# A change to a kernel

A Trainium2 kernel in raw Bass. Each change is traced through the code before it is run; then its result is given, and at the end why.

## The inputs

From the reference program:

~~~python
D_MODEL = 1024
BATCH = 1
SEQ = 128
DEPTH = 2
DEC_BATCH = 1
DEC_SEQ = 512
PAST_LEN = 128
GRID_W = 64
N_MIXERS = 2
N_DA = (DEPTH + 1) // 2
N_ML = DEPTH // 2
DA_HEADS = 8
DA_DK = 64
DA_DV = 2 * DA_DK
DA_QK = DA_HEADS * 2 * DA_DK
DA_V = DA_HEADS * DA_DV
ML_HEADS = 4
ML_DK = D_MODEL // 2 // ML_HEADS
ML_DV = D_MODEL // ML_HEADS
ML_QK = ML_HEADS * ML_DK
ML_V = ML_HEADS * ML_DV
ML_GATES = 2 * 2 * ML_HEADS
ML_IN = 2 * ML_QK + 2 * ML_V + ML_GATES
ML_CHUNK = 64
CONV_W = 3
D_FF = 2816
Q_BLOCK = 128
ROPE_THETA = 10000.0
ALPHA = (2 * DEPTH) ** 0.25
BETA = (8 * DEPTH) ** -0.25
EPS = 1e-5
kernel_name = 'hybrid_diffattn_mlstm_dit_step'
~~~

The reference program's inputs, by name, type and shape:

~~~text
x_prompt: float32 [1, 128, 1024]
x_sample: float32 [1, 512, 1024]
c: float32 [1, 1024]
cache_k: float32 [1, 1, 128, 8, 2, 64]
cache_v: float32 [1, 1, 128, 8, 128]
state_C: float32 [1, 1, 2, 4, 128, 256]
state_n: float32 [1, 1, 2, 4, 128]
state_m: float32 [1, 1, 2, 4]
c_ctx: float32 [1024]
ada_w: float32 [2, 1024, 6144]
ada_b: float32 [2, 6144]
ln_g: float32 [2, 2, 1024]
ln_b: float32 [2, 2, 1024]
da_w_qkv: float32 [1, 1024, 3072]
da_lam: float32 [1, 4, 64]
da_subln: float32 [1, 128]
da_w_o: float32 [1, 1024, 1024]
ml_w_in: float32 [1, 1024, 3088]
ml_conv_w: float32 [1, 3, 1024]
ml_conv_b: float32 [1, 1024]
ml_b_gate: float32 [1, 16]
ml_norm_w: float32 [1, 4, 256]
ml_w_out: float32 [1, 1024, 1024]
ffn_w_up: float32 [2, 1024, 5632]
ffn_conv_w: float32 [2, 3, 5632]
ffn_conv_b: float32 [2, 5632]
ffn_w_down: float32 [2, 2816, 1024]
~~~

## The kernel

This version passes the check below. Parts that the changes do not touch are left out, as marked.

~~~python
import math
from contextlib import ExitStack
import numpy as np
import concourse.bass as bass
from concourse import mybir
F32 = mybir.dt.float32
F32R = mybir.dt.float32r
ALU = mybir.AluOpType
ACT = mybir.ActivationFunctionType
AX = mybir.AxisListType
P = 128
D = 1024
KT = D // P
CTX, LAT = 128, 512
PAST = 128
C0, L0 = 1, CTX + 2
TP = 644
# ... lines 18 to 21 left out
DA_HEADS, DK = 8, 64
ML_HEADS, MDK, MDV = 4, 128, 256
GRID_W = 64
DEPTH = 2
ALPHA = (2 * DEPTH) ** 0.25
EPS = 1e-5
LAM_INIT = 0.8 - 0.6 * math.exp(-0.3 * 0)
QSCALE = DK ** -0.5
KSCALE = MDK ** -0.5
# ... lines 31 to 37 stand in the diff
V_FCW = V_LNB + DEPTH * 2 * KT
V_FCB = V_FCW + DEPTH * 2 * 3 * 2 * GH
V_MCW = V_FCB + DEPTH * 2 * 2 * GH
V_MCB = V_MCW + 3 * KT
V_SUB = V_MCB + KT
V_MNW = V_SUB + 1
V_N0 = V_MNW + KT
V_M0 = V_N0 + 2 * ML_HEADS
V_BG = V_M0 + 2 * ML_HEADS
V_LAM = V_BG + 16
V_COND = V_LAM + 4 * DK
NV = V_COND + 2 * KT
# ... lines 50 to 61 left out
SPANS = ((C0, C0 + CTX, 0), (L0, L0 + LAT, 1))
def _turn_uses():
# ... lines 64 to 76 left out
    return {u: n for n, u in enumerate(order)}
# ... lines 78 to 82 left out
def _ml_uses():
# ... lines 84 to 97 left out
    return {u: n for n, u in enumerate(order)}
# ... lines 99 to 104 left out
ML_ORDER = [at for _, at in sorted((_ml_unit(what, h), 6 * h + c) for h in range(ML_HEADS)
                                   for c, what in enumerate(("q", "k", "v0", "v1", "o0", "o1")))]
GCOL = ((0, 4), (32, 12), (64, 0), (96, 8))
def hybrid_step(nc, a, o):
    ctx = ExitStack()
    with ctx:
        def sb(name, shape, dt=F32, scope=ctx):
            return scope.enter_context(nc.sbuf_tensor(name, shape, dt))
        def ps(name, shape, scope=ctx):
            return scope.enter_context(nc.psum_tensor(name, shape, F32))
        def sem(name):
            return ctx.enter_context(nc.semaphore(name))
        X = sb("X", [P, KT, TP])
        Hh = sb("Hh", [P, KT, TP], F32R)
        Hl = sb("Hl", [P, KT, TP], F32R)
# ... lines 120 to 122 left out
        vec = sb("vec", [P, NV])
        ident = sb("ident", [P, P])
        ones = sb("ones", [P, P])
        mean_w = sb("mean_w", [P, P])
        cond = sb("cond", [P, KT, 2])
        mods = sb("mods", [P, DEPTH * NMOD, 2])
        la = sb("la", [P, KT, 2])
        lb = sb("lb", [P, KT, 2])
# ... lines 131 to 138 left out
        h32 = [h32t[:, k, :] for k in range(2)]
        with ExitStack() as s:
            Gh = sb("Gh", [P, GH, TP], F32R, s)
            Gl = sb("Gl", [P, GH, TP], F32R, s)
            fus = [sb(f"fus{k}", [P, TP + 2], F32, s) for k in range(2)]
            fcv = [sb(f"fcv{k}", [P, TP], F32, s) for k in range(2)]
            fsg = sb("fsg", [P, TP], F32, s)
            fpr = sb("fpr", [P, TP], F32, s)
# ... lines 147 to 156 stand in the diff
            v32 = sb("v32", [P, TP], F32, s)
            Qh = [sb(f"Qh{k}", [P, TP], F32R, s) for k in range(2)]
            Ql = [sb(f"Ql{k}", [P, TP], F32R, s) for k in range(2)]
            KW = TP - 2 + PAST
            Kh = [sb(f"Kh{k}", [P, KW], F32R, s) for k in range(2)]
            Kl = [sb(f"Kl{k}", [P, KW], F32R, s) for k in range(2)]
            Vh = [sb(f"Vh{k}", [P, 6, P], F32R, s) for k in range(2)]
            Vl = [sb(f"Vl{k}", [P, 6, P], F32R, s) for k in range(2)]
# ... lines 165 to 208 left out
                wgl = sb("wgl", [P, KT, GROWS], F32R, g)
            hO = sb("hO", [P, 2, TP], F32, s)
            sig = sb("sig", [P, 2, TP], F32, s)
            hOt = [hO[:, k, :] for k in range(2)]
            gr = [O32m[0:GR, k, :] for k in range(6)]
        pj = [ps(f"pj{k}", [P, 2, 512]) for k in range(1)]
        with ExitStack() as s:
            pj.append(ps("pj1", [P, 2, 512], s))
# ... lines 217 to 223 stand in the diff
            psS = ps("psS", [P, 3 * 512], s)
            psT = ps("psT", [P, 2, 512], s)
            psO = ps("psO", [P, 512], s)
        with ExitStack() as s:
            mS = ps("mS", [P, 2, 512], s)
            mT = ps("mT", [P, 2, 512], s)
            mO = ps("mO", [P, 2, 512], s)
        vec_in, xin, const_in, perm_in, rope_in, ckv_in = (
            sem(n) for n in ("vec_in", "xin", "const_in", "perm_in", "rope_in", "ckv_in"))
        w_landed = [sem(f"w_landed{k}") for k in range(2)]
        w_hi, w_lo = sem("w_hi"), sem("w_lo")
        tile_done = sem("tile_done")
# ... lines 236 to 247 stand in the diff
            sem(n) for n in ("sx_ready", "mu_done", "musq_ready", "sq_ready", "ss_ready", "va_done", "var_ready", "rstd_ready",
                             "rstd_psum", "xn_ready"))
        conv_ready, silu_ready, prod_ready, g_hi, g_ready = (
            sem(n) for n in ("conv_ready", "silu_ready", "prod_ready", "g_hi", "g_ready"))
        out_done, y_ready = sem("out_done"), sem("y_ready")
        lam_prod, lam_exp = sem("lam_prod"), sem("lam_exp")
        sc_done, nmax_ready, exp_ready, att_ready = (sem(n) for n in ("sc_done", "nmax_ready", "exp_ready", "att_ready"))
        t_full, t_free = sem("t_full"), sem("t_free")
        at_hi = sem("at_hi")
        roped, qk_hi, qk_ready, v_hi = (sem(n) for n in ("roped", "qk_hi", "qk_ready", "v_hi"))
        kv_out = [sem("k_out"), sem("v_out")]
        ck_split, sc_part = sem("ck_split"), sem("sc_part")
        ckc_hi = sem("ckc_hi")
        o_full, o_free, osq_ready, onorm, rms_ready = (
            sem(n) for n in ("o_full", "o_free", "osq_ready", "onorm", "rms_ready"))
        (wg_in, wg_clear, tri_in, wgh_ready, wg_ready, g_done, g_copied, ax_ready, ln_ready, lf_ready, a_ready, gm_ready, gx_ready,
         gq_ready, ab_ready, mt_full, mt_free, ms_done, ma_ready, mk_ready, me_ready, mat_hi, mo_full, mo_free,
         msq_ready, mrstd, mconv, msilu, mq_hi, ml_split, mc_hi, c0_in, c0_split, mv_full, mv_hi, mv_lo, c_out, mout_done, sig_ready) = (
            sem(n) for n in (
# ... lines 267 to 273 left out
        def loop(eng, n, body):
            with eng.Fori(0, n) as i:
                body(i)
        @block.sync
        def _(sp):
            sp.dma_start(vec[:, :], a["vecs"]).then_inc(vec_in, 16)
            sp.dma_start(ident[:, :], a["mats"][:, 0]).then_inc(const_in, 16)
            def load(src, pair, k, width, first=False):
                if not first:
                    sp.wait_ge(w_lo, 2 * pair + k - 1)
                sp.dma_start(wraw[k][:, 0:width], src).then_inc(w_landed[k], 16)
            def load_mod():
                w = a["w_ada"]
                for u in range(AS):
                    sp.dma_start(awr[u][:, :, :].rearrange("p a n -> p (a n)"), w[u]).then_inc(aw_landed[u], 16)
# ... lines 289 to 295 stand in the diff
            def load_run(w, base, n, width, at=0):
                def body(i):
                    for k in range(2):
                        load(w[bass.ds(2 * i + k + at, 1)].rearrange("a p n -> p (a n)"), base // 2 + i, k, width)
                loop(sp, n // 2, body)
            load_mod()
            sp.dma_start(perm[:, :], a["mats"][:, 1]).then_inc(perm_in, 16)
            sp.dma_start(rope[:, :, :], a["rope"]).then_inc(rope_in, 16)
# ... lines 304 to 313 left out
            sp.dma_start(wgf[:, :, :], a["w_gate"]).then_inc(wg_in, 16)
            sp.dma_start(trm[:, :, :], a["mats"][:, 4:6]).then_inc(tri_in, 16)
            for v, at in enumerate(ML_ORDER):
# ... lines 317 to 319 left out
            sp.dma_start(o["state_n"], nst[:, :, :].rearrange("p d h -> p (d h)")).then_inc(out_done, 16)
            for d in range(2):
                sp.dma_start(o["state_m"][4 * d:4 * d + 4].rearrange("(a c) -> a c", c=1), mst[32 * d:32 * d + 4, :]).then_inc(out_done, 16)
            for j in range(KT):
                sp.wait_ge(y_ready, j + 1)
                sp.dma_start(o["yT"][:, j], X[:, j, :]).then_inc(out_done, 16)
            sp.wait_ge(out_done, 16 * (KT + 3))
            for w in range(2):
                sp.wait_ge(kv_out[w], 16 * DA_HEADS)
            sp.wait_ge(c_out, 32 * ML_HEADS)
        @block.gpsimd
        def _(pool):
            nc.gpsimd.memset(ones[:, :], 1.0)
            nc.gpsimd.memset(mean_w[:, :], 1.0 / D).then_inc(ones_ready, 1)
            def split_run(base, n, width):
                def body(i):
                    for k in range(2):
                        pool.wait_ge(w_hi, base + 2 * i + k + 1)
                        nc.gpsimd.tensor_tensor(wlo[k][:, 0:width], wraw[k][:, 0:width],
                                                whi[k][:, 0:width].bitcast(F32), ALU.subtract).then_inc(w_lo, 1)
# ... lines 340 to 349 left out
            def output_lo(src, h_inst):
                def body(j):
                    pool.wait_ge(h_hi, KT * h_inst + j + 1)
                    lo, x, hi = (t[:, bass.ds(j, 1), :].rearrange("p a t -> p (a t)") for t in (Hl, src, Hh))
                    nc.gpsimd.tensor_tensor(lo, x, hi.bitcast(F32), ALU.subtract).then_inc(o_ready, 1)
                loop(pool, KT, body)
            def out_split(base, n, width, first):
                for i in range(first, KT):
                    k = i % 2
                    pool.wait_ge(w_hi, base + i + 1)
                    nc.gpsimd.tensor_tensor(wlo[k][:, 0:width], wraw[k][:, 0:width],
                                            whi[k][:, 0:width].bitcast(F32), ALU.subtract).then_inc(w_lo, 1)
# ... lines 362 to 365 left out
            def add_square(n, j):
                pool.wait_ge(sq_ready, KT * n + j + 1)
                if j == 1:
                    if n:
                        pool.wait_ge(va_done, n)
                    nc.gpsimd.tensor_tensor(ss[:, :], sqj[0][:, :], sqj[1][:, :], ALU.add).then_inc(ss_ready, 1)
                else:
                    pool.wait_ge(ss_ready, ADDS * n + j - 1)
                    nc.gpsimd.tensor_tensor(ss[:, :], ss[:, :], sqj[j % 2][:, :], ALU.add).then_inc(ss_ready, 1)
            def h_lo(inst):
                for j in range(KT):
                    pool.wait_ge(h_hi, KT * inst + j + 1)
                    nc.gpsimd.tensor_tensor(Hl[:, j, :], h32[j % 2][:, :], Hh[:, j, :].bitcast(F32), ALU.subtract).then_inc(h_ready, 1)
            def residual(j):
                nc.gpsimd.tensor_scalar(X[:, j, :], X[:, j, :], xa[:, j:j + 1], xb[:, j:j + 1], ALU.mult,
                                        ALU.add).then_inc(x_ready, 1)
            def split_one(v, width):
                pool.wait_ge(w_hi, v + 1)
                nc.gpsimd.tensor_tensor(wlo[v % 2][:, 0:width], wraw[v % 2][:, 0:width],
                                        whi[v % 2][:, 0:width].bitcast(F32), ALU.subtract).then_inc(w_lo, 1)
# ... lines 386 to 403 left out
        def _(pe):
            mm = nc.tensor.matmul
            def tile(pair, k, ks, n_k=KT, src=None, pairs=1, read=None):
                v = 2 * pair + k
                hi, lo = src or (Hh, Hl)
                out = pj[k if pairs == 2 else 0]
                if ks[0] == 0:
                    pe.wait_ge(w_lo, v + 1)
                    if read is None and (not isinstance(v, int) or v > 0):
# ... lines 413 to 415 left out
                for j in ks:
                    wh, wl = whi[k][:, j * P:(j + 1) * P], wlo[k][:, j * P:(j + 1) * P]
                    for n, (w, x) in enumerate(((wh, hi), (wh, lo), (wl, hi))):
                        for c in range(2):
                            last = mm(out[:, c, 0:HALF], w, x[:, j, c * HALF:(c + 1) * HALF],
                                      start=(j == 0 and n == 0), stop=(j == n_k - 1 and n == 2))
                if ks[-1] == n_k - 1:
                    last.then_inc(tile_done, 1)
            FULL = range(KT)
            def first_pair(pair, n_k, ready, base, src=None, reads=((), ())):
                for j in range(n_k):
                    pe.wait_ge(ready, base + j + 1)
                    for k in range(2):
# ... lines 429 to 434 stand in the diff
                        at = 4 * n + q
                        if isinstance(n, int):
# ... lines 437 to 443 stand in the diff
                        n = 2 * i + c
                        if not isinstance(i, int) or i > 0:
# ... lines 446 to 456 stand in the diff
                for i in range(3):
                    body(i)
                with pe.Fori(3, NA) as i:
                    body(i)
                turn_rows(2 * NA - 1, 1)
            def layer_norm_stats(n):
                pe.wait_ge(sx_ready, LAST * (n + 1))
                if n:
                    pe.wait_ge(rstd_psum, n)
                for c in range(2):
                    mm(st_mu[:, c, 0:HALF], mean_w[:, :], sx[:, c * HALF:(c + 1) * HALF], start=True, stop=False)
                pe.wait_ge(ss_ready, ADDS * (n + 1))
                for c in range(2):
                    mm(st_va[:, c, 0:HALF], mean_w[:, :], ss[:, c * HALF:(c + 1) * HALF], start=True, stop=False)
                pe.wait_ge(pj_added, 2 + KT * (RUNS[n] + 1))
                for c in range(2):
                    last = mm(st_mu[:, c, 0:HALF], mean_w[:, :], X[:, LAST, c * HALF:(c + 1) * HALF], start=False, stop=True)
                last.then_inc(mu_done, 1)
                pe.wait_ge(sq_ready, KT * (n + 1))
                for c in range(2):
                    last = mm(st_va[:, c, 0:HALF], mean_w[:, :], sqj[LAST % 2][:, c * HALF:(c + 1) * HALF], start=False, stop=True)
                last.then_inc(va_done, 1)
            def ffn(layer, base, h_inst):
                for half in range(2):
# ... lines 481 to 486 left out
                    if half == 0:
                        first_pair(b // 2, KT, h_ready, KT * h_inst)
                    else:
                        up(0)
                    with pe.Fori(1, GH) as i:
# ... lines 492 to 500 left out
                    with pe.Fori(1, KT // 2) as i:
                        down(i)
            pe.wait_ge(ones_ready, 1)
            modulation()
            def qkv(v, ks):
                tile(v // 2, v % 2, ks)
            def scores(h, st):
# ... lines 508 to 517 left out
                for at, k0, k1, m in spans:
# ... lines 519 to 521 left out
                    for n, (q, kk) in enumerate(((Qh, Kh), (Qh, Kl), (Ql, Kh))):
                        last = mm(psS[:, at:at + k1 - k0], q[par][r, q0:q0 + P], kk[par][r, k0:k1],
# ... lines 524 to 530 left out
            def turn(h, st):
# ... lines 532 to 534 left out
                for c in range(1 if st == 0 else 5):
                    last = nc.tensor.transpose(psT[:, :, :].rearrange("p a b -> p (a b)")[:, c * P:(c + 1) * P],
                                               pr[idx % 2][:, 0, c * P:(c + 1) * P], ident[:, :])
                last.then_inc(t_full, 1)
            def swap(which, n):
                pe.wait_ge(pj_copied, 3 * n + (1 if which == "q" else 2))
                t_wait(USE[which, n])
                src = h32[0] if which == "q" else h32[1]
                mm(psT[:, 0, :], perm[:, :], src[:, L0:L0 + LAT], start=True, stop=True).then_inc(t_full, 1)
            def values_ctx(h):
# ... lines 545 to 548 left out
                for n, (v_, t_) in enumerate(((Vh, Aph), (Vh, Apl), (Vl, Aph))):
                    last = mm(psO[:, 0:CTX], v_[par][:, 5, :], t_[:, :], start=(n == 0), stop=(n == 2))
                last.then_inc(o_full, 1)
            def values_lat(h):
# ... lines 553 to 555 left out
                for c in range(5):
                    for n, (v_, t_) in enumerate(((Vh, Ah), (Vh, Al), (Vl, Ah))):
                        last = mm(psO[:, :], v_[par][:, c, :], t_[:, c, :], start=(c == 0 and n == 0),
                                  stop=(c == 4 and n == 2))
                last.then_inc(o_full, 1)
            def rms(h):
                pe.wait_ge(osq_ready, h + 1)
                t_wait(USE["r", h])
                for c in range(2):
                    last = mm(psT[:, c, 0:HALF], ones[:, :], ss[:, c * HALF:(c + 1) * HALF], start=True, stop=True)
                last.then_inc(t_full, 1)
            def turn_v(h):
                pe.wait_ge(pj_copied, 3 * h + 3)
                t_wait(USE["v", h])
                for c in range(5):
                    col = L0 + c * P if c < 4 else C0
                    last = nc.tensor.transpose(psT[:, :, :].rearrange("p a b -> p (a b)")[:, c * P:(c + 1) * P],
                                               v32[:, col:col + P], ident[:, :])
# ... lines 574 to 629 left out
            pe.wait_ge(h_ready, KT)
# ... lines 631 to 672 left out
            def rows(h, d):
# ... lines 674 to 678 left out
                mm(flatT[:, LAT:LAT + P], pick_h, Ar[r, C0:C0 + CTX], start=True, stop=True).then_inc(mt_full, 1)
            def gate_tables():
# ... lines 681 to 687 left out
                nc.tensor.transpose(flatT[:, 64 * G_WS:64 * G_WS + GR], gr[1][:, C0:C0 + CTX], ident[0:GR, 0:GR]).then_inc(mt_full, 1)
# ... lines 689 to 717 left out
            def m_turn_k(h):
                m_wait(("k", h))
                nc.tensor.transpose(flatT[:, 0:P], h32[1][:, C0:C0 + CTX], ident[:, :]).then_inc(mt_full, 1)
            def m_values(h, part):
                pe.wait_ge(mt_free, MUSE["t", 5 * h + 2 * part] + 1)
# ... lines 723 to 726 left out
                if h + part > 0:
                    pe.wait_ge(mo_free, 3 * h + part)
# ... lines 729 to 753 left out
            def m_square_sum(h):
                pe.wait_ge(msq_ready, h + 1)
                m_wait(("s", h))
                for c in range(2):
                    for w, sq in enumerate((ss[:, c * HALF:(c + 1) * HALF], rs[:, c, :])):
                        last = mm(mT[:, c, 0:HALF], ones[:, :], sq, start=(w == 0), stop=(w == 1))
# ... lines 760 to 836 left out
            for j in range(KT):
                pe.wait_ge(h_ready, KT * 2 + j + 1)
# ... lines 839 to 850 left out
        def _(act):
            fn = nc.scalar.activation
            def split(pair, k, width=D, guard=True):
# ... lines 854 to 856 left out
                nc.scalar.copy(whi[k][:, 0:width], wraw[k][:, 0:width]).then_inc(w_hi, 1)
            def evac(pair, k, dst, pairs=1):
                act.wait_ge(tile_done, 2 * pair + k + 1)
                nc.scalar.copy(dst.rearrange("p (a b) -> p a b", a=2), pj[k if pairs == 2 else 0][:, :, 0:HALF]
                               ).then_inc(pj_copied, 1)
            def h_build(inst, n):
                for j in range(KT):
                    act.wait_ge(xn_ready, KT * n + j + 1)
                    if j >= 2:
                        act.wait_ge(h_ready, KT * (n + 1) + j - 1)
                    for t0, t1, m in SPANS:
                        fn(h32[j % 2][:, t0:t1], X[:, j, t0:t1], ACT.Identity, scale=la[:, j, m:m + 1], bias=lb[:, j, m:m + 1])
                    for t0, t1, m in SPANS:
                        last = fn(Hh[:, j, t0:t1], X[:, j, t0:t1], ACT.Identity, scale=la[:, j, m:m + 1], bias=lb[:, j, m:m + 1])
                    last.then_inc(h_hi, 1)
            def square(n, j):
# ... lines 873 to 875 left out
                fn(sqj[j % 2][:, :], X[:, j, :], ACT.Square).then_inc(sq_ready, 1)
            def layer_norm(n):
                nc.scalar.preload_act_table_set("natural_log_exp_and_others")
                act.wait_ge(mu_done, n + 1)
                fn(rs[:, :, :], st_mu[:, :, 0:HALF], ACT.Square).then_inc(musq_ready, 1)
                act.wait_ge(var_ready, n + 1)
                fn(rs[:, :, :].rearrange("p a b -> p (a b)"), sx[:, 0:TP], ACT.Ln)
                act.drain()
                fn(rs[:, :, :], rs[:, :, :], ACT.Exp, scale=-0.5).then_inc(rstd_ready, 1)
                act.drain()
                nc.scalar.copy(st_va[:, :, 0:HALF], rs[:, :, :]).then_inc(rstd_psum, 1)
# ... lines 887 to 901 left out
            def ffn(layer, base, last=False):
                for half in range(2):
                    b = base + half * (2 * GH + KT)
                    cnt = (2 * layer + half) * GH
                    def body(i, width=D):
                        if not isinstance(i, int) or cnt + i > 0:
# ... lines 908 to 913 left out
                        fn(fsg[:, :], fcv[0][:, :], ACT.Silu).then_inc(silu_ready, 1)
                        act.wait_ge(prod_ready, cnt + i + 1)
                        g = Gh[:, bass.ds(i, 1), :].rearrange("p a t -> p (a t)") if not isinstance(i, int) else Gh[:, i, :]
                        nc.scalar.copy(g, fpr[:, :]).then_inc(g_hi, 1)
                    body(0)
                    with act.Fori(1, GH - 1) as i:
                        body(i)
                    body(GH - 1, WMAX)
                    b += 2 * GH
                    if half:
                        acc_tiles(b, 2 * layer + 1, WMAX, 0 if last else D)
# ... lines 925 to 955 stand in the diff
                    act.wait_ge(ck_split, h)
                act.dma_start(ckv[:, 0, :], a["cache_kT"][h]).then_inc(ckv_in, 16)
                act.dma_start(ckv[:, 1, :], a["cache_v"][h]).then_inc(ckv_in, 16)
            def exps(h, st):
                idx = 5 * h + st
                act.wait_ge(nmax_ready, idx + 1)
                w = CTX if st == 0 else LAT + PAST
                for m in range(2):
                    last = fn(pr[idx % 2][:, m, 0:w], psS[:, 640 * m:640 * m + w], ACT.Exp, bias=sm[:, 2 + m:3 + m],
                              scale=QSCALE, accum_out=sm[:, 4 + m:5 + m])
                last.then_inc(exp_ready, 1)
            def turned(h, st):
                act.wait_ge(t_full, USE["t", 5 * h + st] + 1)
                if st == 0:
                    nc.scalar.copy(Aph[:, :], psT[:, 0, 0:CTX]).then_inc(at_hi, 1)
                else:
                    i = QT[st]
                    nc.scalar.copy(Ah[:, :, i * P:(i + 1) * P], psT[:, :, :].rearrange("p a b -> p (a b)")[:, 0:5 * P].rearrange(
# ... lines 974 to 976 left out
            def copy_q(n):
                if n > 0:
                    act.wait_ge(qk_ready, 2 * n - 1)
                evac(3 * n // 2, 3 * n % 2, h32[0][:, :])
# ... lines 981 to 990 left out
            def q_hi(n):
                act.wait_ge(roped, 2 * n + 1)
                nc.scalar.copy(Qh[n % 2][:, :], h32[0][:, :]).then_inc(qk_hi, 1)
            def cache_hi(n):
                act.wait_ge(ckv_in, 32 * (n + 1))
                nc.scalar.copy(Kh[n % 2][:, L0 + LAT:KW], ckv[:, 0, :])
                nc.scalar.copy(Vh[n % 2][:, 4, :], ckv[:, 1, :]).then_inc(ckc_hi, 1)
            def k_hi(n):
                act.wait_ge(roped, 2 * n + 2)
                nc.scalar.copy(Kh[n % 2][:, 0:L0 + LAT], h32[1][:, 0:L0 + LAT]).then_inc(qk_hi, 1)
            def values_hi(h):
                act.wait_ge(t_full, USE["v", h] + 1)
                t = psT[:, :, :].rearrange("p a b -> p (a b)")[:, 0:5 * P].rearrange("p (c q) -> p c q", c=5)
                nc.scalar.copy(Vh[h % 2][:, 0:4, :], t[:, 0:4, :])
                nc.scalar.copy(Vh[h % 2][:, 5, :], t[:, 4, :]).then_inc(v_hi, 1)
            def output_hi(src, done, tiles, per=1):
                for j in tiles:
                    act.wait_ge(done, j // per + 1)
                    nc.scalar.copy(Hh[:, j, :], src[:, j, :]).then_inc(h_hi, 1)
            def o_out(h, span, w):
                act.wait_ge(o_full, 2 * h + w + 1)
                nc.scalar.copy(O32[:, h, span[0]:span[1]], psO[:, 0:span[1] - span[0]]).then_inc(o_free, 1)
            def o_square(h):
                act.drain()
                fn(ss[:, :], O32[:, h, :], ACT.Square).then_inc(osq_ready, 1)
            def rms(h):
                act.wait_ge(t_full, USE["r", h] + 1)
                fn(rs[:, :, :], psT[:, :, 0:HALF], ACT.Ln, scale=1.0 / P, bias=EPS).then_inc(t_free, 1)
                act.drain()
                fn(rs[:, :, :], rs[:, :, :], ACT.Exp, scale=-0.5).then_inc(rms_ready, 1)
            def head(h):
# ... lines 1022 to 1041 left out
                if nxt:
                    load_cache(h + 1)
                    copy_kv(h + 1, 0, h32[1])
# ... lines 1045 to 1067 left out
            fn(lam[:, 2:4], lam[:, 0:2], ACT.Exp).then_inc(lam_exp, 1)
# ... lines 1069 to 1073 left out
            copy_kv(0, 0, h32[1])
# ... lines 1075 to 1093 left out
            for r, c in GCOL:
                last = nc.scalar.copy(wgh[:, :, r:r + 4], wgf[:, :, c:c + 4])
# ... lines 1096 to 1099 left out
            fn(gr[0], mS[0:GR, :, 0:HALF], ACT.Identity, bias=gbias[0:GR, :])
            fn(gr[1], mS[64:64 + GR, :, 0:HALF], ACT.Identity, bias=gbias[64:64 + GR, :]).then_inc(g_copied, 1)
# ... lines 1102 to 1109 left out
            def m_exps(h, st):
# ... lines 1111 to 1116 left out
                for d in range(2):
                    bias = gq[:, G_MAX + i, d, h:h + 1]
# ... lines 1119 to 1125 left out
            def m_ab(h, d):
                act.wait_ge(mt_full, MUSE["a", 2 * h + d] + 1)
                nc.scalar.copy(ab[:, d, :], flat[:, d * P:d * P + 3 * P]).then_inc(ab_ready, 1)
            def m_turned(h, st):
                i = QT[st]
                act.wait_ge(mt_full, MUSE["t", 5 * h + st] + 1)
                if i == 4:
                    nc.scalar.copy(mAph[:, :], flat[:, 0:P]).then_inc(mat_hi, 1)
                else:
                    c = (i % 2) * P
                    nc.scalar.copy(mAh[:, :, c:c + P], flat[:, 0:6 * P].rearrange("p (c q) -> p c q", c=6)).then_inc(mat_hi, 1)
            def m_out(h, part):
                act.wait_ge(mo_full, 3 * h + part + 1)
                if part == 0 and h > 0:
                    act.wait_ge(mout_done, h)
                at, w = (C0, P) if part == 0 else (L0 + (part - 1) * 2 * P, 2 * P)
                nc.scalar.copy(hO[:, :, at:at + w], mO[:, :, 0:w]).then_inc(mo_free, 1)
            def m_silu(h, w):
                act.wait_ge(mconv, 2 * h + w + 1)
                fn(h32[w][:, :], h32[w][:, :], ACT.Silu).then_inc(msilu, 1)
            def m_q_hi(h):
# ... lines 1147 to 1149 left out
                nc.scalar.copy(mQh[:, :], h32[0][:, :]).then_inc(mq_hi, 1)
            def m_k_hi(h):
                n0 = vec[:, V_N0:V_N0 + 2 * ML_HEADS].rearrange("p (d h) -> p d h", d=2)[:, :, h]
                act.wait_ge(msilu, 2 * h + 2)
                nc.scalar.copy(mKh[:, 0:TP - 2], h32[1][:, 0:TP - 2])
                nc.scalar.copy(mKh[:, TP - 2 + P:TP + P], n0).then_inc(mq_hi, 1)
            def m_v_hi(h, w):
                act.wait_ge(mv_full, 2 * h + w + 1)
                t = mO[:, :, :].rearrange("p a b -> p (a b)")[:, 0:5 * P].rearrange("p (c q) -> p c q", c=5)
                nc.scalar.copy(vc[:, w * P:(w + 1) * P], t[:, 4, :])
                nc.scalar.copy(mVh[:, :, w * P:(w + 1) * P], t).then_inc(mv_hi, 1)
            def m_load_c(h):
                act.dma_start(c0[:, :, :], a["state_C"][:, h]).then_inc(c0_in, 16)
            def m_c_hi(h):
                act.wait_ge(c0_in, 16 * (h + 1))
                nc.scalar.copy(mCh[:, :, :], c0[:, :, :]).then_inc(mc_hi, 1)
            def m_states(h):
                act.wait_ge(mt_full, MUSE["n", h] + 1)
                act.wait_ge(c0_split, h + 1)
                nc.scalar.copy(nst[:, :, h:h + 1], mT[:, :, MDV:MDV + 1])
                nc.scalar.copy(cst[:, :, :], mT[:, :, 0:MDV]).then_inc(mt_free, 1)
# ... lines 1171 to 1173 left out
            def m_squares(h):
                act.wait_ge(mt_free, MUSE["c", h] + 1)
                fn(ss[:, :], hO[:, 0, :], ACT.Square)
                fn(rs[:, :, :].rearrange("p a b -> p (a b)"), hO[:, 1, :], ACT.Square).then_inc(msq_ready, 1)
            def m_rstd(h):
                act.wait_ge(mt_full, MUSE["s", h] + 1)
                fn(rs[:, :, :], mT[:, :, 0:HALF], ACT.Ln, scale=1.0 / MDV, bias=EPS).then_inc(mt_free, 1)
                act.drain()
                fn(rs[:, :, :], rs[:, :, :], ACT.Exp, scale=-0.5).then_inc(mrstd, 1)
            def m_sigmoid(t):
                act.drain()
                fn(t, t, ACT.Sigmoid).then_inc(sig_ready, 1)
                table()
            def m_head(h):
                prev, last = h > 0, h + 1 == ML_HEADS
                def early(w):
                    if last:
                        mevac(f"o{w}", h, h32[w][:, :])
# ... lines 1192 to 1194 left out
                if prev:
                    m_ab(h, 0)
                    act.wait_ge(mk_ready, h + 1)
                    mevac("v0", h, h32[0][:, :])
# ... lines 1199 to 1203 left out
                    mevac("v1", h, h32[1][:, :])
# ... lines 1205 to 1260 left out
            def gate_exps():
                act.wait_ge(gm_ready, 1)
                m0 = gm0[0:GR, :]
                fn(gr[4][:, L0:TP], gr[3][:, L0:TP], ACT.Exp, scale=-1.0, bias=m0)
                fn(gr[4][:, 0:L0], gr[3][:, 0:L0], ACT.Exp, scale=-1.0)
                fn(gr[5], gr[5], ACT.Exp, scale=-1.0)
                fn(gr[1][:, C0:C0 + CTX], Ar[0:GR, C0:C0 + CTX], ACT.Exp, bias=gnb[0:GR, :]).then_inc(gx_ready, 1)
            mevac("q", 0, sx[:, 1:TP + 1])
            act.wait_ge(ax_ready, 1)
            fn(gr[2], gr[2], ACT.Exp, scale=-1.0)
            act.drain()
            fn(gr[2], gr[2], ACT.Ln, bias=1.0).then_inc(ln_ready, 1)
# ... lines 1273 to 1290 left out
            for j in range(KT):
                act.wait_ge(xn_ready, KT * 3 + j + 1)
                fn(X[:, j, :], X[:, j, :], ACT.Identity, scale=xa[:, j:j + 1], bias=xb[:, j:j + 1]).then_inc(y_ready, 1)
        @block.vector
        def _(dve):
            tt, ts, stt = nc.vector.tensor_tensor, nc.vector.tensor_scalar, nc.vector.scalar_tensor_tensor
            def col(i, n=1):
                return vec[:, bass.ds(i, n)] if not isinstance(i, int) else vec[:, i:i + n]
            def add_bias(pm, t0, t1):
                b = vec[:, V_ADAB + t0:V_ADAB + t1]
                tt(mods[:, t0:t1, :], pm[:, t0:t1, :], b[:, :, None].to_broadcast([P, t1 - t0, 2]), ALU.add)
                dve.drain()
            def copy_rows(n, slot):
                dve.wait_ge(aw_used, KT // 2 * (n + 1))
# ... lines 1305 to 1322 stand in the diff
            def coefficients(ln, shift=None, scale=None):
                at = (2 * ln[0] + ln[1]) * KT
                g, b = vec[:, V_LNG + at:V_LNG + at + KT], vec[:, V_LNB + at:V_LNB + at + KT]
                if shift is None:
                    ts(xa[:, :], g, 1.0, None, ALU.mult)
                    ts(xb[:, :], b, 1.0, None, ALU.mult)
                    dve.drain()
                    return
                ts(xa[:, :], g, ALPHA, None, ALU.mult)
                ts(xb[:, :], b, ALPHA, None, ALU.mult)
                ts(la[:, :, :], scale, 1.0, None, ALU.add)
                dve.drain()
                tt(lb[:, :, :], la[:, :, :], b[:, :, None].to_broadcast([P, KT, 2]), ALU.mult)
                dve.drain()
                tt(lb[:, :, :], lb[:, :, :], shift, ALU.add)
                tt(la[:, :, :], la[:, :, :], g[:, :, None].to_broadcast([P, KT, 2]), ALU.mult)
# ... lines 1339 to 1343 left out
            def gated(base, gate, acc):
                if acc:
                    nc.vector.memset(sx[:, :], 0.0)
                    for k in range(2):
                        clear_pads(h32[k])
                    dve.drain()
                def tile(j, k):
                    dve.wait_ge(tile_done, base + j + 1)
                    for bank, c0, c1, at, m in PIECES:
                        x = X[:, bass.ds(j, 1), at:at + c1 - c0].rearrange("p a t -> p (a t)")
                        gt = mods[:, bass.ds(gate + j, 1), m]
                        last = stt(out=x, in0=pj[k][:, bank, c0:c1], scalar=gt, in1=x, op0=ALU.mult, op1=ALU.add)
# ... lines 1356 to 1363 left out
                for j in range(KT):
                    tile(j, j % 2)
                    if j < LAST:
                        dve.drain()
                        tt(sx[:, 0:TP], sx[:, 0:TP], X[:, j, :], ALU.add).then_inc(sx_ready, 1)
                        dve.drain()
            def layer_norm(n):
# ... lines 1371 to 1373 left out
                stt(out=sx2, in0=rs[:, :, :], scalar=-1.0, in1=st_va[:, :, 0:HALF], op0=ALU.mult, op1=ALU.add)
                dve.drain()
                ts(sx[:, 0:TP], sx[:, 0:TP], 0.0, EPS, ALU.max, ALU.add).then_inc(var_ready, 1)
# ... lines 1377 to 1379 left out
                for j in range(KT):
                    x = X[:, j, :].rearrange("p (a b) -> p a b", a=2)
                    tt(x, x, st_va[:, :, 0:HALF], ALU.mult)
                    dve.drain()
                    tt(x, x, st_mu[:, :, 0:HALF], ALU.subtract).then_inc(xn_ready, 1)
            def ffn(layer, base):
# ... lines 1386 to 1389 left out
                for half in range(2):
# ... lines 1391 to 1395 left out
                    def body(i):
                        for k in range(2):
# ... lines 1398 to 1400 left out
                            ts(c[:, :], f[:, 1:TP + 1], tap[1], col(b0 + 2 * i + k), ALU.mult, ALU.add)
                            dve.drain()
                            stt(out=c[:, :], in0=f[:, 0:TP], scalar=tap[0], in1=c[:, :], op0=ALU.mult, op1=ALU.add)
                            dve.drain()
                            stt(out=c[:, :], in0=f[:, 2:TP + 2], scalar=tap[2], in1=c[:, :], op0=ALU.mult,
                                op1=ALU.add).then_inc(conv_ready, 1)
# ... lines 1407 to 1411 left out
                        gh, gl = (g[:, bass.ds(i, 1), :].rearrange("p a t -> p (a t)") for g in (Gh, Gl))
                        tt(gl, fpr[:, :], gh.bitcast(F32), ALU.subtract).then_inc(g_ready, 1)
                    loop(dve, GH, body)
                    if half == 0:
                        dve.wait_ge(x_ready, KT * (2 * layer + 1))
                    if half:
                        if layer == 0:
                            coefficients((0, 1), mod(1, 0), mod(1, 1))
                        else:
                            coefficients((1, 1))
                    gated(b + 2 * GH, layer * NMOD + 5 * KT, half == 1)
# ... lines 1423 to 1443 stand in the diff
            lv = vec[:, V_LAM:V_LAM + 4 * DK].rearrange("p (a b) -> p a b", a=4)
            tt(lamp[:, :, :], lv[:, 0:4:2, :], lv[:, 1:4:2, :], ALU.mult)
            dve.drain()
            nc.vector.tensor_reduce(lam[:, 0:2], lamp[:, :, :], AX.X, ALU.add).then_inc(lam_prod, 1)
            ts(lam[:, 6:7], vec[:, V_SUB:V_SUB + 1], 1.0 - LAM_INIT, None, ALU.mult)
            for j in range(KT):
                clear_pads(O32[:, j, :])
            dve.wait_ge(lam_exp, 1)
            stt(out=lam[:, 4:5], in0=lam[:, 3:4], scalar=-LAM_INIT, in1=lam[:, 2:3], op0=ALU.add, op1=ALU.subtract)
            dve.drain()
            def nmax(h, st):
# ... lines 1455 to 1457 left out
                nc.vector.tensor_reduce(sm[:, 0:2], s_, AX.X, ALU.max)
                dve.drain()
                ts(sm[:, 2:4], sm[:, 0:2], -QSCALE, None, ALU.mult).then_inc(nmax_ready, 1)
            def combine(h, st):
# ... lines 1462 to 1470 left out
                stt(out=p_[:, 0, 0:w], in0=p_[:, 1, 0:w], scalar=sm[:, 8:9], in1=p_[:, 0, 0:w], op0=ALU.mult,
                    op1=ALU.add).then_inc(att_ready, 1)
            def turned(h, st):
                dve.wait_ge(at_hi, 5 * h + st + 1)
                if st == 0:
                    tt(Apl[:, :], psT[:, 0, 0:CTX], Aph[:, :].bitcast(F32), ALU.subtract).then_inc(t_free, 1)
                else:
                    i = QT[st]
                    t = psT[:, :, :].rearrange("p a b -> p (a b)")[:, 0:5 * P].rearrange("p (c q) -> p c q", c=5)
                    tt(Al[:, :, i * P:(i + 1) * P], t, Ah[:, :, i * P:(i + 1) * P].bitcast(F32), ALU.subtract).then_inc(t_free, 1)
            def rotate(which, n):
                src = h32[0] if which == "q" else h32[1]
# ... lines 1483 to 1487 left out
                tt(x, x, sx[:, 0:LAT], ALU.add).then_inc(roped, 1)
                dve.drain()
            def q_lo(n):
                dve.wait_ge(qk_hi, 2 * n + 1)
                tt(Ql[n % 2][:, :], h32[0][:, :], Qh[n % 2][:, :].bitcast(F32), ALU.subtract).then_inc(qk_ready, 1)
            def k_lo(n):
                par = n % 2
                dve.wait_ge(ckc_hi, n + 1)
                tt(Kl[par][:, L0 + LAT:KW], ckv[:, 0, :], Kh[par][:, L0 + LAT:KW].bitcast(F32), ALU.subtract)
                tt(Vl[par][:, 4, :], ckv[:, 1, :], Vh[par][:, 4, :].bitcast(F32), ALU.subtract).then_inc(ck_split, 1)
                dve.wait_ge(qk_hi, 2 * n + 2)
                tt(Kl[par][:, 0:L0 + LAT], h32[1][:, 0:L0 + LAT], Kh[par][:, 0:L0 + LAT].bitcast(F32),
                   ALU.subtract).then_inc(qk_ready, 1)
            def values_lo(n):
# ... lines 1502 to 1504 left out
                tt(Vl[par][:, 0:4, :], t[:, 0:4, :], Vh[par][:, 0:4, :].bitcast(F32), ALU.subtract)
                tt(Vl[par][:, 5, :], t[:, 4, :], Vh[par][:, 5, :].bitcast(F32), ALU.subtract).then_inc(t_free, 1)
# ... lines 1507 to 1551 left out
            dve.wait_ge(x_scaled, KT)
# ... lines 1553 to 1557 left out
            def gate_columns():
# ... lines 1559 to 1562 left out
                for r, c in GCOL:
                    stt(out=gtmp[r:r + 4, :], in0=vec[r:r + 4, V_BG + c:V_BG + c + 4], scalar=1.0, in1=ident[r:r + 4, r:r + 4],
                        op0=ALU.mult, op1=ALU.mult, accum_out=gbias[r:r + 4, :])
                dve.drain()
                for d in range(2):
                    r, c = 32 * d, V_M0 + ML_HEADS * d
                    stt(out=gtmp[r:r + 4, :], in0=vec[r:r + 4, c:c + 4], scalar=1.0, in1=ident[r:r + 4, r:r + 4],
# ... lines 1570 to 1577 left out
            for r, c in GCOL:
                last = tt(wgl[:, :, r:r + 4], wgf[:, :, c:c + 4], wgh[:, :, r:r + 4].bitcast(F32), ALU.subtract)
# ... lines 1580 to 1586 left out
            ts(mKh[:, TP - 2:TP - 2 + P], ident[:, :], 1.0, None, ALU.mult)
            ts(mKl[:, TP - 2:TP - 2 + P], ident[:, :], 0.0, None, ALU.mult)
# ... lines 1589 to 1593 left out
            def gate_rows():
# ... lines 1595 to 1598 left out
                stt(out=gr[0], in0=gr[0], scalar=0.0, in1=gr[2], op0=ALU.min, op1=ALU.subtract)
# ... lines 1600 to 1604 left out
                for span in (lat, ctx_):
                    scan(b[:, span], ones_.to_broadcast([GR, span.stop - span.start]), gr[0][:, span], 0.0, ALU.mult, ALU.add)
# ... lines 1607 to 1611 left out
                tt(Ar[0:GR, :], gr[1], b, ALU.subtract).then_inc(a_ready, 1)
# ... lines 1613 to 1637 left out
            def m_mask(h, d):
# ... lines 1639 to 1642 left out
                tt(am[:, d, :].rearrange("p (i k) -> p i k", i=5), t, trm[:, d, None, :].to_broadcast([P, 5, P]),
                   ALU.add).then_inc(mt_free, 1)
            def m_combine(h, st):
# ... lines 1646 to 1679 left out
                stt(out=mA[:, d0:d0 + P], in0=mW[:, 1, d0:d0 + P], scalar=mdn[:, 7:8], in1=mA[:, d0:d0 + P], op0=ALU.mult,
                    op1=ALU.add).then_inc(ma_ready, 1)
            def m_turned(h, st):
                i = QT[st]
                dve.wait_ge(mat_hi, 5 * h + st + 1)
                if i == 4:
                    tt(mApl[:, :], flat[:, 0:P], mAph[:, :].bitcast(F32), ALU.subtract).then_inc(mt_free, 1)
                else:
                    c = (i % 2) * P
                    tt(mAl[:, :, c:c + P], flat[:, 0:6 * P].rearrange("p (c q) -> p c q", c=6),
                       mAh[:, :, c:c + P].bitcast(F32), ALU.subtract).then_inc(mt_free, 1)
            def m_conv(h, w):
# ... lines 1692 to 1702 left out
                stt(out=c[:, :], in0=sx[:, 2:TP + 2], scalar=tap[2], in1=c[:, :], op0=ALU.mult,
                    op1=ALU.add).then_inc(mconv, 1)
# ... lines 1705 to 1707 left out
            def m_k_lo(h):
# ... lines 1709 to 1711 left out
                tt(mKl[:, 0:TP - 2], h32[1][:, 0:TP - 2], mKh[:, 0:TP - 2].bitcast(F32), ALU.subtract).then_inc(mk_ready, 1)
            def m_v_lo(h, w):
                dve.wait_ge(mv_hi, 2 * h + w + 1)
                t = mO[:, :, :].rearrange("p a b -> p (a b)")[:, 0:5 * P].rearrange("p (c q) -> p c q", c=5)
                tt(mVl[:, :, w * P:(w + 1) * P], t, mVh[:, :, w * P:(w + 1) * P].bitcast(F32), ALU.subtract).then_inc(mv_lo, 1)
            def m_c_lo(h):
                dve.wait_ge(mc_hi, h + 1)
                tt(mCl[:, :, :], c0[:, :, :], mCh[:, :, :].bitcast(F32), ALU.subtract).then_inc(c0_split, 1)
# ... lines 1720 to 1818 left out
def _layout(x):
# ... lines 1820 to 1825 left out
    pick = lambda v, h: cols(v)[:, order[h]]
    fcw, fcb = x["ffn_conv_w"], x["ffn_conv_b"]
    rows = lambda v: np.broadcast_to(v.reshape(1, -1), (P, v.size))
    vec = [cols(x["ada_b"])] + [cols(x["ln_g"]), cols(x["ln_b"])]
# ... lines 1830 to 1872 left out
~~~

## The check

Each version is built for the chip and then run in the instruction-level simulator with its race detector on. The run must end, and the outputs must be finite and agree with the reference within bounds. A version can fail by a data race, a semaphore race, a deadlock, NaN or inf, wrong values, a read of memory that it has not written, or a refusal by the build. The simulator fills memory that was never written with NaN and refuses most reads of bytes that still belong to an earlier tile. The race detector takes semaphore waits and drains, with what follows from them, as order. Queue order serves between TensorE's matmuls and transposes, except in the row-tile case below; on another engine it does not order a compute instruction's write after an earlier compute instruction's read, whatever the distance. It also counts as data races, when nothing orders them, two engines on one PSUM bank and 32-partition quadrant, reads included; two matmuls from different row tiles of one tiling mode into one bank and quadrant; and two Pool instructions in which different Q7 cores both read or both write the same 16 partitions, the cores being counted from each operand's start partition. A wait on an engine's compute instruction covers its earlier compute instructions. Most reads of SBUF or PSUM bytes last written under another tensor's name are refused, padding included.

## Change 1, to the kernel above

~~~diff
--- before.py
+++ after.py
@@ -31,7 +31,7 @@
 NMOD = 6 * KT
 AS = KT
 NA = DEPTH * NMOD // AS
-BUILD = 3
+ROWS = 98
 V_ADAB = 0
 V_LNG = V_ADAB + DEPTH * NMOD
 V_LNB = V_LNG + DEPTH * 2 * KT
@@ -147,10 +147,7 @@
             sqj = [sb(f"sqj{k}", [P, TP], F32, s) for k in range(2)]
         with ExitStack() as s:
             awr = [sb(f"awr{k}", [P, 2, 512], F32, s) for k in range(AS)]
-            ahi = [sb(f"ahi{k}", [P, 2, 512], F32R, s) for k in range(AS // 2)]
-            alo = [sb(f"alo{k}", [P, 2, 512], F32R, s) for k in range(AS // 2)]
-            arow = [sb(f"arow{k}", [4, 512], F32, s) for k in range(2)]
-            condr = sb("condr", [P, KT, 4], F32R, s)
+            arow = [sb(f"arow{k}", [ROWS, 512], F32, s) for k in range(2)]
             pick = sb("pick", [P, 2], F32, s)
         with ExitStack() as s:
             O32 = sb("O32", [P, KT, TP], F32, s)
@@ -217,7 +214,7 @@
             st_mu = ps("st_mu", [P, 2, 512], s)
             st_va = ps("st_va", [P, 2, 512], s)
         with ExitStack() as s:
-            prow = [ps(f"prow{k}", [4, 512], s) for k in range(2)]
+            prow = [ps(f"prow{k}", [ROWS, 512], s) for k in range(2)]
             pmod0 = ps("pmod0", [P, 2 * KT, 2], s)
             pmod1 = ps("pmod1", [P, DEPTH * NMOD, 2], s)
         with ExitStack() as s:
@@ -236,12 +233,10 @@
         pj_copied = sem("pj_copied")
         pj_added = sem("pj_added")
         aw_landed = [sem(f"aw_landed{k}") for k in range(AS)]
-        aw_hi = sem("aw_hi")
-        aw_lo = sem("aw_lo")
         coef_ready, x_scaled = sem("coef_ready"), sem("x_scaled")
         aw_used = sem("aw_used")
         row_copied, row_turned = sem("row_copied"), sem("row_turned")
-        cond_hi, cond_ready, ones_ready = sem("cond_hi"), sem("cond_ready"), sem("ones_ready")
+        cond_ready, rows_clear, ones_ready = sem("cond_ready"), sem("rows_clear"), sem("ones_ready")
         h32_ready, h_hi, h_ready = sem("h32_ready"), sem("h_hi"), sem("h_ready")
         o_ready, x_ready = sem("o_ready"), sem("x_ready")
         sx_ready, mu_done, musq_ready, sq_ready, ss_ready, va_done, var_ready, rstd_ready, rstd_psum, xn_ready = (
@@ -289,7 +284,7 @@
                 sp.dma_start(X[:, :, :], a["xT"]).then_inc(xin, 16)
                 def body(i):
                     for k in range(AS):
-                        sp.wait_ge(aw_lo, AS * i + k + 1)
+                        sp.wait_ge(aw_used, AS * i + k + 1)
                         sp.dma_start(awr[k][:, :, :].rearrange("p a n -> p (a n)"), w[bass.ds(AS * i + AS + k, 1)].rearrange(
                             "a p n -> p (a n)")).then_inc(aw_landed[k], 16)
                 loop(sp, NA - 1, body)
@@ -429,6 +424,7 @@
                         tile(pair, k, [j], n_k, src, pairs=2, read=reads[k])
             def modulation():
                 pe.wait_ge(cond_ready, 1)
+                pe.wait_ge(rows_clear, 1)
                 def turn_rows(n, slot):
                     pe.wait_ge(row_copied, n + 1)
                     for q in range(4):
@@ -437,7 +433,7 @@
                             out = (pmod0 if at < 2 * KT else pmod1)[:, at, :]
                         else:
                             out = pmod1[:, bass.ds(at, 1), :].rearrange("p a b -> p (a b)")
-                        last = mm(out, arow[slot][:, q * P:(q + 1) * P], pick[0:4, :], start=True, stop=True)
+                        last = mm(out, arow[slot][:, q * P:(q + 1) * P], pick[0:ROWS, :], start=True, stop=True)
                     last.then_inc(row_turned, 1)
                 def body(i):
                     for c in range(2):
@@ -446,11 +442,10 @@
                             pe.wait_ge(row_copied, n - 1)
                         for kp in range(KT // 2):
                             k = KT // 2 * c + kp
-                            pe.wait_ge(aw_lo, AS * i + k + 1)
+                            pe.wait_ge(aw_landed[k], 16 * (i + 1))
                             for r in range(2):
-                                for part, w in enumerate((ahi[k % 4], alo[k % 4])):
-                                    last = mm(prow[c][:, :], condr[:, 2 * kp + r, :], w[:, r, :],
-                                              start=(kp + r + part == 0), stop=(kp == KT // 2 - 1 and r + part == 2))
+                                g = 32 * ((2 * kp + r) % 4)
+                                last = mm(prow[c][g:g + 2, :], cond[:, 2 * kp + r, :], awr[k][:, r, :], start=(kp < 2), stop=(kp >= 2))
                             last.then_inc(aw_used, 1)
                         if not isinstance(i, int) or n > 0:
                             turn_rows(n - 1, 1 - c)
@@ -925,31 +920,19 @@
                     else:
                         out_tiles(b, WMAX)
             act.wait_ge(vec_in, 16)
-            fn(cond[:, :, :].rearrange("p a b -> p (a b)"), vec[:, V_COND:V_COND + 2 * KT], ACT.Silu)
-            act.drain()
-            nc.scalar.copy(condr[:, :, 0:2], cond[:, :, :]).then_inc(cond_hi, 1)
-            def modulation(i, build=False):
-                for k in range(AS):
-                    act.wait_ge(aw_landed[k], 16 * (i + 1))
-                    if not isinstance(i, int) or AS * i + k >= 4:
-                        act.wait_ge(aw_used, AS * i + k - 3)
-                    nc.scalar.copy(ahi[k % 4][:, :, :], awr[k][:, :, :]).then_inc(aw_hi, 1)
-                    if build and k == 1:
-                        x, hh = (t[:, bass.ds(i - BUILD, 1), :].rearrange("p a t -> p (a t)") for t in (X, Hh))
-                        act.wait_ge(h_ready, i - BUILD)
-                        for t0, t1, m in SPANS:
-                            fn(h32[0][:, t0:t1], x[:, t0:t1], ACT.Identity, scale=la[:, bass.ds(i - BUILD, 1), m],
-                               bias=lb[:, bass.ds(i - BUILD, 1), m])
-                        act.drain()
-                        nc.scalar.copy(hh, h32[0][:, :]).then_inc(h_hi, 1)
-                    if build and k == 4:
-                        fn(x, x, ACT.Copy, scale=ALPHA).then_inc(x_scaled, 1)
-            for i in range(BUILD):
-                modulation(i)
+            fn(cond[:, :, :].rearrange("p a b -> p (a b)"), vec[:, V_COND:V_COND + 2 * KT], ACT.Silu).then_inc(cond_ready, 1)
+            def build(j):
+                x, hh = X[:, j, :], Hh[:, j, :]
+                if j:
+                    act.wait_ge(h_ready, j)
+                for t0, t1, m in SPANS:
+                    fn(h32[0][:, t0:t1], x[:, t0:t1], ACT.Identity, scale=la[:, j, m:m + 1], bias=lb[:, j, m:m + 1])
+                act.drain()
+                nc.scalar.copy(hh, h32[0][:, :]).then_inc(h_hi, 1)
+                fn(x, x, ACT.Copy, scale=ALPHA).then_inc(x_scaled, 1)
             act.wait_ge(coef_ready, 1)
-            with act.Fori(BUILD, BUILD + KT) as i:
-                modulation(i, build=True)
-            modulation(NA - 1)
+            for j in range(KT):
+                build(j)
             split(0, 0, guard=False)
             def load_cache(h):
                 if h > 0:
@@ -1305,18 +1288,9 @@
                 if not isinstance(n, int) or n > 1:
                     dve.wait_ge(row_turned, n - 1)
                 nc.vector.tensor_copy(arow[slot][:, :], prow[slot][:, :]).then_inc(row_copied, 1)
-            def modulation(i, build=False):
-                for k in range(AS):
-                    dve.wait_ge(aw_hi, AS * i + k + 1)
-                    tt(alo[k % 4][:, :, :], awr[k][:, :, :], ahi[k % 4][:, :, :].bitcast(F32), ALU.subtract).then_inc(aw_lo, 1)
-                    if k == 3:
-                        if not isinstance(i, int) or i > 0:
-                            copy_rows(2 * i - 1, 1)
-                        if build:
-                            hl, hh = (h[:, bass.ds(i - BUILD, 1), :].rearrange("p a t -> p (a t)") for h in (Hl, Hh))
-                            dve.wait_ge(h_hi, i - (BUILD - 1))
-                            tt(hl, h32[0][:, :], hh.bitcast(F32), ALU.subtract).then_inc(h_ready, 1)
-                copy_rows(2 * i, 0)
+            def build_lo(j):
+                dve.wait_ge(h_hi, j + 1)
+                tt(Hl[:, j, :], h32[0][:, :], Hh[:, j, :].bitcast(F32), ALU.subtract).then_inc(h_ready, 1)
             def mod(layer, which):
                 at = layer * NMOD + which * KT
                 return mods[:, at:at + KT, :]
@@ -1423,21 +1397,26 @@
             nc.vector.memset(xa[:, :], 0.0).then_inc(pj_added, 1)
             nc.vector.memset(xb[:, :], 0.0).then_inc(pj_added, 1)
             dve.wait_ge(const_in, 16)
-            tt(pick[:, :], ident[:, 0:2], ident[:, 2:4], ALU.add)
-            dve.wait_ge(cond_hi, 1)
-            tt(condr[:, :, 2:4], cond[:, :, :], condr[:, :, 0:2].bitcast(F32), ALU.subtract).then_inc(cond_ready, 1)
+            tt(pick[:, :], ident[:, 0:2], ident[:, 32:34], ALU.add)
+            for k in range(2):
+                nc.vector.memset(prow[k][:, :], 0.0)
+            tt(pick[:, :], pick[:, :], ident[:, 64:66], ALU.add)
+            dve.drain()
+            tt(pick[:, :], pick[:, :], ident[:, 96:98], ALU.add).then_inc(rows_clear, 1)
             clear_pads(h32[0])
-            for i in range(BUILD):
-                modulation(i)
+            for n in range(6):
+                copy_rows(n, n % 2)
             dve.wait_ge(row_turned, 2 * KT // 4)
             add_bias(pmod0, 0, 2 * KT)
             ts(la[:, :, :], mod(0, 1), 1.0, None, ALU.add)
             dve.wait_ge(xin, 16)
             ts(lb[:, :, :], mod(0, 0), 1.0, None, ALU.mult).then_inc(coef_ready, 1)
-            with dve.Fori(BUILD, BUILD + KT) as i:
-                modulation(i, build=True)
-            modulation(NA - 1)
-            copy_rows(2 * NA - 1, 1)
+            for j in range(KT):
+                build_lo(j)
+                for n in (6 + 2 * j, 7 + 2 * j):
+                    copy_rows(n, n % 2)
+            for n in range(6 + 2 * KT, 2 * NA):
+                copy_rows(n, n % 2)
             dve.wait_ge(row_turned, 2 * NA)
             add_bias(pmod1, 2 * KT, DEPTH * NMOD)
             dve.wait_ge(vec_in, 16)
~~~

### Trace

1. Hunks in order.
- `BUILD` goes, `ROWS = 98` comes.
- SBUF: `ahi`, `alo`, `condr` go; `arow` grows from 4 to 98 partitions.
- PSUM: `prow` grows to 98 partitions, 512 fp32 each as before.
- Semaphores: `aw_hi`, `aw_lo`, `cond_hi` go; `rows_clear` comes.
- SP: the refill of `awr[k]` waits on `aw_used`.
- PE: wait on `rows_clear`; `turn_rows` contracts over `pick[0:ROWS, :]`; fp32 matmuls go straight from `cond` and `awr` into `prow[c][g:g+2]`.
- ACT: weight copies go; `build(j)` is a static loop of 8.
- DVE: `alo` subtractions go; `build_lo(j)`, static `copy_rows`, new `pick`, two `prow` memsets.

2. Space. `awr` 8 × 4096 = 32768 bytes, `arow` 2 × 2048, `pick` 8: the scope falls by over 32 KiB. `prow` stays one bank each. No sum needed.

3. `awr` ring. SP fills slots 0..7, then waits `aw_used >= AS*i+k+1`. PE at trip i, slot k = 4c+kp, waits `aw_landed[k]` at 16(i+1) and raises `aw_used` on the r=1 matmul, so the count after slot k is 8i+k+1. Trip 0, k=0: SP needs 1. Middle, i=5, k=3: 44. Last refill i=10, k=7: 88; PE then needs 16·12 on each slot, and 12 DMAs have gone to each. Each refill follows the read of its slot, and one slot's semaphore never has two DMAs in flight.

4. Do the groups accumulate rightly? g = 32·((2kp+r) % 4): kp=0 gives 0, 32; kp=1 gives 64, 96; kp=2 gives 0, 32; kp=3 gives 64, 96. `start=(kp < 2)` opens each quadrant once and `stop=(kp >= 2)` closes each once. Four groups are open in one bank, but the Trainium skill's PSUM page says that `first_mm` clears bits only over the bank and the quadrants written. No group clears another's bits.

5. Is the placement legal? Output starts are 0, 32, 64, 96 with M=2, K=128 from partition 0. The TensorE page derives the column tile from the output's start partition and lists all four. All these matmuls share row tile 0, so the row-tile conflict is absent, and column tiles write disjoint partitions. Stationary `cond[:, 2kp+r, :]` is [128, 2], moving `awr[k][:, r, :]` is [128, 512], both fp32, like the `mean_w` matmuls. Output is one bank wide.

6. Who writes rows 2..31, 34..63, 66..95 of `prow`? The copy reads all 98, and a contraction with 0 would turn NaN into NaN. The memsets of `prow[k][:, :]` zero all 98 rows. The matmuls name only two rows per quadrant; bits are set on the rest but data stays. The rows stay 0 for all 24 chunks.

7. Is PE behind those memsets? `rows_clear` rises on the third `pick` addition, which follows a drain after the memsets; `pe.wait_ge(rows_clear, 1)` precedes every matmul here. `cond_ready` comes from the Silu itself, so PE's read of `cond` is ordered too.

8. `pick` values: the sum of ident columns 0:2, 32:34, 64:66, 96:98. Rows 0, 32, 64, 96 select column 0; rows 1, 33, 65, 97 column 1. `turn_rows` thus adds the four partial sums for each condition. Together they cover all eight `cond` chunks, kp 0..3 × r 0..1, same terms as before without the hi/lo split.

9. Is the second `pick` addition safe? DVE queue: `tt(pick, ident, ident)`, memset `prow[0]`, memset `prow[1]`, `tt(pick, pick, ident)`, drain, `tt(pick, pick, ident)`. The second reads and rewrites what the first wrote, with no drain between. Nothing earlier reads `pick`, so this is not the write after a read which queue order never covers on VectorE. It is a read and write after a write, with two full instructions between. The VectorE page finds a stale read between consecutive instructions and says that one intervening DVE op removes it. The stated detector rule excludes distance only for write-after-read. The third addition, which does write after a read, is behind the drain. This remains the thinnest order in the change.

10. Row ring. PE chunk n waits `row_copied >= n-1` from i=1; DVE's `copy_rows(n)` waits `aw_used >= 4(n+1)` and from n=2 `row_turned >= n-1`. n=0: 4. n=5: 24 and 4; PE turned row 3 after chunk 4, count 4. n=23: 96 and 22; row 21 is turned after chunk 22, count 22. `turn_rows(23)` closes with `row_turned` 24 = 2·NA. DVE copies 6 + 16 + 2 = 24. No cycle; copy reads and PE writes of one `prow` bank alternate by these waits.

11. `add_bias(pmod0, 0, 16)` waits `row_turned` 4: rows 0..3 give columns 0..15. Row 4 onwards goes to `pmod1`. Its `vec` read precedes DVE's own `vec_in` wait; but `row_turned` follows PE's `cond_ready` wait, and that Silu waited `vec_in`. Ordered.

12. Build loop. DVE waits `xin` before raising `coef_ready`, so ACT's X reads follow the DMA. ACT j: waits `h_ready >= j`, writes `h32[0]`, drains, copies to `Hh`, raises `h_hi`. DVE waits `h_hi >= j+1`, writes `Hl`, raises `h_ready`. At j=1, ACT's overwrite of `h32[0]` follows DVE's read at count 1, and that read followed ACT's copy. `fn(x, x, ACT.Copy, ...)` rewrites X after the drain that covers the Identity reads. j=7: `h_ready` reaches 8, `x_scaled` 8, as PE and DVE await. The h32 pads are cleared before `coef_ready`.

13. Does ACT now run ahead into aliased SBUF? It leaves the builds before modulation ends, then does `split(0, 0, guard=False)`. The hosts of `ckv`, `perm` and `wraw` are left out. In the old version the `perm` and `wraw` writes already ran beside live `ahi`, `alo` and `arow` uses, whose byte range contains the new `arow` and `pick`; only the low `awr` slots had been ordered, and there O32 starts the overlapping scope. O32's pad clears on DVE follow `row_turned` 24. ACT's lam exponent depends on data DVE produces after that same wait, and evacuations wait on `tile_done`, behind PE's modulation. Nothing printed fails.

14. `arow` WAR: DVE rewrites slot n%2 only after `row_turned >= n-1`, meaning row n-2 was turned. Closed.

15. Weighing: counts, values, PSUM quadrants and initialisation hold. The riskiest access is the undrained second `pick` addition, closed by the two intervening memsets; next is the column-tiled fp32 output at partition 96, allowed by the start-partition rule. The forecast is a pass.

Verdict before the run: it passes the check (chance of passing: 75 in 100).

### Result

The version failed with a data race.

~~~text
RaceCondition: Single-core race (core 0)
READ(pick) without proper synchronization with prior op WRITE(pick) which is DVE instruction #3, but this READ is only synchronized with DVE instructions through #0.
Prior Instruction I-10141 : DVE TensorTensor wait:S[const_in]>=16 out=[dt.float32@pick_set:[[2, 128], [1, 2]]] in=[dt.float32@ident_set:[[128, 128], [1, 2]], dt.float32@ident_set+32:[[128, 128], [1, 2]]] op=AluOpType.add 
Current Instruction I-10144 : DVE TensorTensor out=[dt.float32@pick_set:[[2, 128], [1, 2]]] in=[dt.float32@pick_set:[[2, 128], [1, 2]], dt.float32@ident_set+64:[[128, 128], [1, 2]]] op=AluOpType.add 
~~~

## Trying a fix

Step 9 of the trace examined this access but wrongly cleared it. The current instruction, I-10144, reads `pick` with ident offset 64: it is the addition of `ident[:, 64:66]`. The prior one, I-10141, is DVE instruction #3, the addition of `ident[:, 32:34]`, which writes `pick`. The read is synchronized only through DVE #0. Between the two stand just the memsets of `prow[0]` and `prow[1]`; the change added this second addition with neither drain nor wait before it. Intervening instructions are no order that the check accepts. The printed drain comes after the read and serves only the third addition. The repair needs a drain between the memset loop and the second addition. The later drain must stay, since the third addition reads and overwrites `pick` again.

~~~diff
--- before.py
+++ after.py
@@ -1401,4 +1401,5 @@
             for k in range(2):
                 nc.vector.memset(prow[k][:, :], 0.0)
+            dve.drain()
             tt(pick[:, :], pick[:, :], ident[:, 64:66], ALU.add)
             dve.drain()
~~~

The new drain orders the first write of `pick` before the second addition, and the kept drain does so for the third. No semaphore count, tile size or value changes, and a DVE drain waits on no other engine, so no deadlock comes from it. The remaining risk is a second fault that the early race hid: the quadrant groups in `prow`, or ACT running ahead into overlapping SBUF. The printed waits make both unlikely, so a pass is expected. Chance of passing: 80 in 100.

The patched version passed the check.

The run confirms that one drain before the second addition closes the race and that no second fault stood behind it in the simulator; the patched version was not run on a chip. The patch cures the fault with real order and keeps the whole change. The forecast's "The printed waits make both unlikely" claimed too much: the quadrant groups rest on the zero-region rule and not on waits, and whether ACT runs ahead into live bytes turns on buffer placement in left-out lines. The third addition already had its drain, and no other printed place needs one.

## Why change 1 failed

The deciding rule is the check's: its race detector takes semaphore waits and drains, with what follows from them, as order, and among compute instructions grants queue order only between TensorE's matmuls and transposes, except in the row-tile case. A VectorE read after a write therefore needs one of the two, whatever stands between. Before the change, `pick` had one addition and no later DVE read, so no such pair existed.

For a chip, the Trainium skill's VectorE page reports that one intervening DVE op removed the stale same-engine read. Here there are two, so harm is unlikely and the objection is likely the checker's alone.

The trace in hindsight. Step 9 found the exact pair, then closed it with "one intervening DVE op removes it" and "The stated detector rule excludes distance only for write-after-read". The first is a chip measurement and says nothing of the detector. The second took a clause about writes after reads to let distance serve for reads after writes, although the check names waits and drains as order.

Step 15 repeated the error by naming "the two intervening memsets" as what closes the access.

Step 13's "Nothing printed fails" does not settle the overlap it raised, since the buffers' placement is left out. The patched version's pass shows no fault there in the simulator. The recounted semaphore values in steps 3, 10 and 12 agree with the code.

To carry over. When one VectorE assignment becomes a chain that reads its own result, look for a drain or semaphore wait between each write and the next read. Intervening instructions may suffice on the chip by the VectorE page's measurement, but the check names only waits and drains as order on this engine, and the two memsets here did not serve.
